# A change to a kernel

A Trainium2 kernel in Tile. Each change is traced through the code before it is run; then its result is given, and at the end why.

## The inputs

From the reference program:

~~~python
D_MODEL = 1024
BATCH = 1
SEQ = 2048
DEPTH = 1
CHUNK = 64
MEM_LEN = 256
FOX_HEADS = 8
FOX_HEAD_DIM = 64
FOX_WIDTH = FOX_HEADS * FOX_HEAD_DIM
POOL_WIDTH = D_MODEL - FOX_WIDTH
POOL_WINDOWS = (2, 4, 8, 16)
POOL_GROUPS = len(POOL_WINDOWS)
POOL_GROUP_DIM = POOL_WIDTH // POOL_GROUPS
IN_COLS = 3 * FOX_WIDTH + POOL_WIDTH + FOX_HEADS
MEM_HEADS = 4
MEM_HEAD_DIM = 128
MEM_WIDTH = MEM_HEADS * MEM_HEAD_DIM
D_FF = ((-(-8 * D_MODEL // 3) + 255) // 256) * 256
Q_BLOCK = 128
EPS = 1e-6
kernel_name = "fox_pool_hybrid_encoder"
_drawn_inputs = setup_inputs
def setup_inputs(seed: int = 0) -> dict:
    key = jax.random.key(seed)
    ks = jax.random.split(key, 24)
    f32 = jnp.float32
    D = D_MODEL
    def nrm(k, shape, fan_in):
        return jax.random.normal(k, shape, f32) * (fan_in ** -0.5)
    def gain(k, shape):
        return 1.0 + 0.05 * jax.random.normal(k, shape, f32)
    return {
        "x": jax.random.normal(ks[0], (BATCH, SEQ, D), f32),
        "mem": jax.random.normal(ks[1], (BATCH, MEM_LEN, D), f32),
        "g_mix": gain(ks[2], (DEPTH, D)),
        "w_in": nrm(ks[3], (DEPTH, D, IN_COLS), D),
        "b_forget": 3.0 + 0.5 * jax.random.normal(ks[4], (DEPTH, FOX_HEADS), f32),
        "g_q_fox": gain(ks[5], (DEPTH, FOX_HEAD_DIM)),
        "g_k_fox": gain(ks[6], (DEPTH, FOX_HEAD_DIM)),
        "w_pool": nrm(ks[7], (DEPTH, POOL_GROUPS, POOL_GROUP_DIM, POOL_GROUP_DIM), POOL_GROUP_DIM),
        "pool_scale": gain(ks[8], (DEPTH, POOL_WIDTH)),
        "w_out": nrm(ks[9], (DEPTH, D, D), D),
        "g_mem_q": gain(ks[10], (DEPTH, D)),
        "g_mem_kv": gain(ks[11], (DEPTH, D)),
        "w_mem_q": nrm(ks[12], (DEPTH, D, MEM_WIDTH), D),
        "w_mem_kv": nrm(ks[13], (DEPTH, D, 2 * MEM_WIDTH), D),
        "g_q_mem": gain(ks[14], (DEPTH, MEM_HEAD_DIM)),
        "g_k_mem": gain(ks[15], (DEPTH, MEM_HEAD_DIM)),
        "w_mem_out": nrm(ks[16], (DEPTH, MEM_WIDTH, D), MEM_WIDTH),
        "g_ffn": gain(ks[17], (DEPTH, D)),
        "w_gate_up": nrm(ks[18], (DEPTH, D, 2 * D_FF), D),
        "w_down": nrm(ks[19], (DEPTH, D_FF, D), D_FF),
    }
def setup_inputs(seed=0):
    import zlib
    import numpy as np
    out = dict(_drawn_inputs(seed))
    spreads = {}
    factors = {'g_q_fox': 6.075,
     'g_k_fox': 5.966,
     'g_mem_q': 8.0,
     'g_mem_kv': 8.0,
     'g_q_mem': 8.0,
     'g_k_mem': 8.0,
     'g_ffn': 8.0}
    for name, (base, spread) in spreads.items():
        noise = np.random.default_rng([zlib.crc32(name.encode()), seed]).standard_normal(out[name].shape)
        drawn = base * np.exp(spread * noise) if base else spread * noise
        out[name] = __import__('jax').numpy.asarray(drawn.astype(out[name].dtype))
    for name, factor in factors.items():
        out[name] = (out[name] * factor).astype(out[name].dtype)
    return out
~~~

## The kernel

This version passes the check below. Parts that the changes do not touch are left out, as marked.

~~~python
from contextlib import ExitStack
import concourse.bass as bass
import concourse.tile as tile
from concourse import mybir
from concourse.masks import make_identity
from concourse._compat import with_exitstack
F32 = mybir.dt.float32
F32R = mybir.dt.float32r
AF = mybir.ActivationFunctionType
ALU = mybir.AluOpType
AX = mybir.AxisListType
PSUM = bass.MemoryType.PSUM
DRAM = bass.MemoryType.DRAM
P = 128
S = 2048
D = 1024
KD = D // P
NT = S // P
# ... lines 19 to 24 left out
MH = 4
MW = MH * P
# ... lines 27 to 33 left out
def block_kernel(ctx: ExitStack, tc: tile.TileContext, x, xT, memT, cols, rows, w_qkvf, w_p, w_pool, w_out,
# ... lines 35 to 38 left out
    act, dve, pool, pe, sp = nc.scalar, nc.vector, nc.gpsimd, nc.tensor, nc.sync
    def opened(stack, name, bufs=1, **kw):
        return stack.enter_context(tc.tile_pool(name=name, bufs=bufs, reuse_waits="tile", **kw))
    def f(ap):
        return ap.bitcast(F32)
    def sub_hi(lo, src, hi, eng=None):
# ... lines 45 to 64 left out
    pscale, gq_mem, gk_mem = colt[:, 24:28], colt[:, 28:29], colt[:, 29:30]
# ... lines 66 to 88 left out
    mkvd = dr.tile([4, P, 1024], F32, name="mkvd")
# ... lines 90 to 95 left out
    B = 256
# ... lines 97 to 106 left out
    xp = opened(xstack, "xp", side="right")
    class Slots:
# ... lines 109 to 111 left out
        def take(self, dt):
            n = self.free.pop(0)
            return n, self.pl.tile(self.shape, dt, tag=f"{self.name}{n}", name=f"{self.name}{n}", bufs=1)
# ... lines 115 to 117 left out
    class Slot:
        def __init__(self, dt=F32):
            self.of = jobs_in[0]
            self.n, self.t = self.of.take(dt)
            self.v = self.t[:, :TB]
        def free(self):
            self.of.free.append(self.n)
    xsl = Slots(xp, [P, 2, B], "xl", 9)
    xlow = []
    def x_load(b, src=xTk, qs=range(4)):
        while len(xlow) > 4:
            xsl.free.append(xlow.pop(0))
        tiles = []
# ... lines 131 to 135 left out
    def x_split(tiles, part=None, qs=range(4)):
        for q in qs:
            n, raw = tiles[q]
            hi = xp.tile([P, 2, B], F32R, tag="xhi", name="xhi", bufs=8)
# ... lines 140 to 145 left out
            m, lo = xsl.take(F32R)
# ... lines 147 to 154 left out
    def split_gain(hi, lo, raw, gain):
        act.activation(hi, raw, AF.Copy, scale=gain)
        dve.scalar_tensor_tensor(out=lo, in0=raw, scalar=gain, in1=f(hi), op0=ALU.mult, op1=ALU.subtract)
    def split(hi, lo, raw, gain=None, eng=None):
        if gain is None:
            act.copy(hi, raw)
            sub_hi(lo, raw, hi, eng)
        else:
            split_gain(hi, lo, raw, gain)
# ... lines 164 to 169 left out
    def load_head_part(h, head, n):
        qs, kh, kl, cb = head
        m, ts = h % 4, slice(512 * n, 512 * (n + 1))
        sp.dma_start(f(qs[:, ts]), qkT[h // 4][n][m])
        for a in range(2):
            as_ = slice(a * DH, (a + 1) * DH)
            sp.dma_start(f(kh[as_, ts]), qkT[2 + h // 4][n][m, :DH])
            sp.dma_start(f(kl[as_, ts]), qkT[2 + h // 4][n][m, DH:])
# ... lines 178 to 187 left out
    head0, zs_home = [], hpa
    with xstack, in_order(EN.DVE, EN.Activation, EN.Pool, EN.SP):
        msmall = opened(xstack, "msmall", side="right")
# ... lines 191 to 278 left out
        for b in range(1, NB):
# ... lines 280 to 284 left out
            zs = [zpp.tile([P, 2, B], F32, tag="z", name="zp", bufs=4) for _ in range(2)]
# ... lines 286 to 294 left out
            stores.append(keep_p(b, zs, 1))
# ... lines 296 to 301 left out
        def project(i, j, hs, ls, ns):
            zps = {n: zpp.tile([P, ZB], F32, tag="z", name="zps", bufs=4) for n in ns}
            ts = slice(j * P, (j + 1) * P)
            for n in ns:
                sl = slice(n * ZB, (n + 1) * ZB)
# ... lines 307 to 349 left out
        def to_heads(i, zr, qs, queue=sp):
            for q in qs:
                st = stage("st")
                tp = tpp.tile([P, 4, P], F32, tag="tp", name="tp", bufs=3)
                for e in range(4):
                    pe.transpose(tp[:, e, :].bitcast(F32R),
                                 zr[:, 4 * q + e].rearrange("p a d -> p (a d)"), identr[:])
                act.copy(st[:], tp[:])
                queue.dma_start(qkT[q][i // 4][:, :, i % 4 * P:(i % 4 + 1) * P].rearrange("h p t -> p h t"), st[:])
        wpool, rbs, tails = [], {}, [small([P, HIS], f"tail{g}") for g in range(NG)]
        def pool_weights():
            raw = Slot()
            sp.dma_start(raw.v.rearrange("p (g c) -> p g c", g=NG), w_pool.rearrange("g c d -> c g d"))
            wpool.extend(Slot(F32R) for _ in range(2))
            split(wpool[0].v, wpool[1].v, raw.v)
            raw.free()
        def window_load(g, T):
            if g == 0:
                rbs[T] = Slot()
                sp.dma_start(rbs[T].v, rstdd[T].rearrange("t q -> (t q)").partition_broadcast(P))
            s = Slot()
# ... lines 371 to 373 left out
        def window(g, T, s):
            pT = s.t
            tt(quad(pT[:, HIS:]), quad(pT[:, HIS:]), rbs[T].v.rearrange("p (t q) -> p q t", q=4), ALU.mult)
            if g == NG - 1:
                rbs.pop(T).free()
# ... lines 379 to 385 left out
            for st in range(g + 1):
                sh = 1 << st
                lead = 2 * sh - 1
                nx = Slot()
                tt(nx.t[:, lead:], cur.t[:, lead:], cur.t[:, lead - sh:HIS + TB - sh], ALU.add)
                if cur is not s:
                    cur.free()
# ... lines 393 to 402 left out
            cur.free()
            return s
        def window_cast(s):
            mh = Slot(F32R)
            act.copy(mh.v, s.t[:, HIS:])
            return s, mh
        def window_rest(s, mh):
            ml = Slot(F32R)
            sub_hi(ml.v, s.t[:, HIS:], mh.v)
            s.free()
            return mh, ml
        def pooled(g, T, mx):
            ps = one_bank()
            gs = slice(g * P, (g + 1) * P)
            mm3(ps[:], (wpool[0].v[:, gs], wpool[1].v[:, gs]), tuple(m.v for m in mx), True, True)
            for m in mx:
                m.free()
            po = Slot()
            def rest():
                act.activation(po.v, ps[:], AF.Copy, scale=pscale[:, g:g + 1])
                pool.dma_start(poolT[T][g * P:(g + 1) * P, :], po.v)
                po.free()
            return rest
        def out_sums_load(n):
            k, cs = n // 2, slice(n % 2 * B, (n % 2 + 1) * B)
            r = [Slot() for _ in range(3)]
# ... lines 429 to 433 left out
        def out_sums(n, r):
            k, cs = n // 2, slice(n % 2 * B, (n % 2 + 1) * B)
            b11, b12 = r[0].v[:, :B], r[0].v[:, B:]
            b21, b22 = r[1].v[:, :B], r[1].v[:, B:]
            t3 = r[2].v[:, :B]
            tt(t3, b22, b12, ALU.subtract)
            tt(b12, b12, b11, ALU.subtract)
            tt(b22, b22, b12, ALU.subtract)
            tt(b21, b21, b22, ALU.subtract)
            for nm, v in (("t3", t3), ("t1", b12), ("t2", b22), ("t4", b21)):
                pool.dma_start(osum[nm][:, k, cs], v)
            for s in r:
# ... lines 446 to 453 stand in the diff
                               channel_multiplier=-1)
            pool.memset(cp[4], 0.0)
            yield
            flv = fl[:].rearrange("p h i -> p (h i)")
            dve.tensor_scalar(out=mn, in0=flv, scalar1=0.0, scalar2=None, op0=ALU.min)
            dve.scalar_tensor_tensor(out=e, in0=mn, scalar=2.0, in1=flv, op0=ALU.mult, op1=ALU.subtract)
            act.activation(e, e, AF.Exp)
# ... lines 461 to 465 left out
            tot, loc = both[:, :HN], both[:, HN:2 * HN]
            pe.matmul(tot, lhsT=ones[:], rhs=e, start=True, stop=True)
            pe.matmul(loc, lhsT=utri, rhs=e, start=True, stop=True)
            dve.tensor_copy(cp[3], tot)
            for i in range(1, NT):
                pool.tensor_tensor(out=car[:, :, i:i + 1], in0=car[:, :, i - 1:i], in1=tots[:, :, i - 1:i], op=ALU.add)
            yield
            dve.tensor_tensor(out=e, in0=loc, in1=cp[4], op=ALU.add)
            yield
            ctp = one_bank()
# ... lines 476 to 483 stand in the diff
        def load_kv(n):
            a, k = divmod(n, KD)
            s = Slot() if n < EARLY else None
            kvraw[n] = s, s.v if s else kvp.tile([P, MW], F32, tag="kr", name="kr", bufs=10)[:]
            sp.dma_start(kvraw[n][1], w_mem_kv[k * P:(k + 1) * P, a * MW:(a + 1) * MW])
        def split_kv(n):
            k = n % KD
            s, raw = kvraw.pop(n)
            if n < 2:
                hl = [Slot(F32R) for _ in range(2)]
                kvw[n] = tuple(h_.v for h_ in hl)
            else:
                t_ = kvp.tile([P, 2, MW], F32R, tag="kw", name="kw", bufs=7)
                kvw[n] = t_[:, 0], t_[:, 1]
            split(*kvw[n], raw, g_mem_kv[:, k:k + 1])
            if s:
                s.free()
        def kv(n):
            a, k = divmod(n, KD)
            for m in range(2):
                if k == 0:
                    kvb[a, m] = zpp.tile([P, MW], F32, tag="z", name=f"kv{m}{a}", bufs=4)
                mh, ml = x_part(xt, k)
                ms_ = slice(m * P, (m + 1) * P)
                mm3(kvb[a, m][:], (mh[:, ms_], ml[:, ms_]), kvw[n], k == 0, k == KD - 1)
# ... lines 509 to 515 left out
        LAST = NT - 1
        for b in range(NB):
            hs, ls = x_parts(xt)
            for j in range(2):
# ... lines 520 to 534 left out
                for n in range(4):
                    zps.update(project(i, j, hs, ls, (n,)))
# ... lines 537 to 541 left out
                    if mxs:
                        w, m = mxs.pop(0)
# ... lines 544 to 546 left out
                    if n == 0:
                        wins = [(w, window(w % NG, w // NG, pts.pop(w))) for w in averages(i)]
# ... lines 549 to 558 left out
                if "sums" in jobs:
                    out_sums(sums_at.index(i), jobs.pop("sums"))
# ... lines 561 to 566 left out
                if i == LAST - 2:
                    for s_ in wpool:
                        s_.free()
                if j == 0:
                    if b + 1 < NB:
                        x_split(xt)
                    else:
                        mpart = Slot()
                        x_split(xt, mpart)
        i = LAST
        cum = cumulated()
        next(cum)
        z, vq = slab(i % 2), slab(3)
# ... lines 580 to 588 stand in the diff
            for c in range(2):
# ... lines 590 to 598 stand in the diff
        next(cum)
        scaled(i, 1, z, zp1)
        split_kv(0)
        split_kv(1)
        zp0 = project(i, 1, hs, ls, (0,))[0]
        to_heads(i - 1, zr, range(4))
        was.close()
        kvp = opened(xstack, "kvp", side="right")
        scaled(i, 0, z, zp0)
        here[0] = kvp
# ... lines 609 to 620 stand in the diff
        hpb = opened(hps, "hpb")
        hpa, hpb = hpb, hpa
# ... lines 623 to 639 stand in the diff
        split_kv(10)
        kv(8)
        to_heads(LAST, zr, range(4), pool)
        mks, msk = ([Slot() for _ in range(2)] for _ in range(2))
        heads_of = lambda v: v.rearrange("p (h d) -> p h d", h=MH)
        for m in range(2):
# ... lines 646 to 652 stand in the diff
        for m in range(2):
            ms = small([P, MH], "mkms", 2)
            dve.tensor_reduce(out=ms[:], in_=heads_of(msk[m].v), axis=AX.X, op=ALU.add)
            rk.append(small([P, MH], "mkr", 2))
            rsqrt(rk[m][:], ms[:], 1.0 / P)
        split_kv(12)
        kv(10)
        split_kv(13)
        kv(11)
        for m in range(2):
            tt(heads_of(mks[m].v), heads_of(mks[m].v), rk[m][:].unsqueeze(2).to_broadcast([P, MH, P]), ALU.mult)
        split_kv(14)
# ... lines 665 to 689 stand in the diff
    SHARE = 8
    ob, first_pair = {}, {}
    pair_tiles = lambda p_: (8 * (p_ // 4) + p_ % 4, 8 * (p_ // 4) + p_ % 4 + 4)
    def load_part(raw, src, i):
        sp.dma_start(raw, src[i // 4][:, i % 4 * P:(i % 4 + 1) * P].rearrange("(k p) t -> p k t", p=P))
    def load_first_pair():
        v = hp.tile([P, NT, P], F32R, tag="v", name="v", bufs=2)
        raw = [f(v[:, 4 * n:4 * n + 4]) for n in range(2)]
        lo = hp.tile([P, 4, P], F32R, tag="cm", name="x12l", bufs=3)
        hi = hp.tile([P, 4, P], F32R, tag="cm", name="x12h", bufs=3)
        load_part(raw[0], catT, 0)
        load_part(raw[1], poolT, 0)
        first_pair["x11"] = v[:, 8:12], v[:, 12:16]
        first_pair["x12"] = hi[:], lo[:]
        return raw
    def split_first_pair(raw):
        for r, nm in zip(raw, ("x11", "x12")):
            hi, lo = first_pair[nm]
            act.copy(hi, r)
            sub_hi(lo, r, hi)
            first_pair[nm] = tuple(t_.rearrange("p k t -> p (k t)") for t_ in (hi, lo))
    def load_first_second(raw):
# ... lines 712 to 714 left out
        first_pair["raw"] = [r.rearrange("p k t -> p (k t)") for r in (raw[0], x21, raw[1])]
    with ExitStack() as c0:
# ... lines 717 to 723 left out
        def later(n, fn):
            due.append([n, fn])
# ... lines 726 to 731 left out
        def score_items(unit):
# ... lines 733 to 737 left out
            for q in range(4):
# ... lines 739 to 741 left out
                unit["rows"].append(s)
# ... lines 743 to 747 left out
                for c in range(b + 1):
                    w = min(512, n - 512 * c)
                    wn = max(256, w)
                    cs = slice(512 * c, 512 * c + w)
# ... lines 752 to 757 left out
                    if c == b:
                        ng = mx[:, 4:5] if b else mx[:, 0:1]
                        if b:
                            later(3, lambda mx=mx, ng=ng: dve.tensor_reduce(out=ng, in_=mx[:, :b + 1], axis=AX.X,
                                                                             op=ALU.min))
                        def expo(s=s, l=l, q=q, ng=ng, n=n, g=0):
                            w2 = min(1024, n - 1024 * g)
                            sl = slice(1024 * g, 1024 * g + w2)
                            act.activation(s[:, sl], s[:, sl], AF.Exp, bias=ng, scale=-1.0, accum_out=l[:, q, g:g + 1])
                        later(EX, expo)
                        if n > 1024:
                            later(EX + X2, lambda expo=expo: expo(g=1))
                    yield True
            later(EX + X2 + INV, lambda: inverse(unit))
        def inverse(unit):
# ... lines 773 to 778 left out
            later(BACK, lambda: inverse_back(unit))
# ... lines 780 to 783 left out
        def finish(unit, acc):
# ... lines 785 to 788 left out
            later(SCALE, lambda: scale(unit, fo))
# ... lines 790 to 795 left out
        def value_items(unit):
# ... lines 797 to 813 left out
            for j in range(nk):
                q0 = max(0, j - 4 * b)
                qa = min(q0, 2)
                tp = tps.tile([P, 512], F32, tag="tp", name="tp", bufs=3)
                for q in range(q0, 4):
                    pe.transpose(tp[:, q * P:(q + 1) * P], unit["rows"][q][:, j * P:(j + 1) * P], ident[:])
                ph = tpool.tile([P, 512], F32R, tag="ph", name="ph", bufs=5)
                pl = tpool.tile([P, 512], F32R, tag="pl", name="pl", bufs=5)
                if qa < q0:
                    for t_ in (ph, pl):
                        pool.memset(f(t_[:, qa * P:q0 * P]), 0.0)
                sl = slice(q0 * P, 512)
                nchunk[0] += 1
                lag = LAG
                if nchunk[0] % SHARE == 0 and 0 < j < nk - 4:
                    lag += 2
                    pf = tpool.tile([P, 512], F32, tag="pf", name="pf", bufs=2)
                    act.copy(pf[:], tp[:])
                    pool.tensor_tensor(out=ph[:], in0=pf[:], in1=ones[:, 0:1].to_broadcast([P, 512]), op=ALU.mult)
                    sub_hi(pl[:], pf[:], ph[:], pool)
                else:
                    act.copy(ph[:, sl], tp[:, sl])
                    sub_hi(pl[:, sl], tp[:, sl], ph[:, sl])
                wait.append([lag, (j, qa, ph, pl)])
# ... lines 838 to 842 left out
            later(2, drain)
        heads = {0: (*head0, v0)}
        units = [dict(u=(h, b)) for h in range(H) for b in range(NT // 4)]
        def halves(pl):
            t_ = [slab(n, pl, F32R) for n in range(4)]
            return [(t_[n // 4][:, n % 4 * 512:(n % 4 + 1) * 512], t_[2 + n // 4][:, n % 4 * 512:(n % 4 + 1) * 512])
                        for n in range(8)]
        def load_out_quarters():
            parts = halves(hpa)
            for n, (hi, lo) in enumerate(parts):
                ob[("b11", "b21")[n // 4], n % 4] = hi, lo
                def load(n=n, hi=hi, lo=lo):
                    raw = spool.tile([P, 512], F32, tag="s0", name="wor", bufs=4)
                    sp.dma_start(raw[:], w_out[n * P:(n + 1) * P, :512])
                    later(14, lambda: split(hi, lo, raw[:], eng=pool))
                later(4 + 4 * n, load)
        def load_out_sums():
            parts = halves(hpb)
            for c in range(4):
                nm = ("t2", "t1")[c // 2]
                raw = spool.tile([P, 1024], F32, tag="s1", name="wos", bufs=4)
# ... lines 864 to 870 stand in the diff
                if b == (1 if h else 2) and h + 1 < H:
                    heads[h + 1] = load_head(h + 1, (hpa, hpb)[(h + 1) % 2])
                if b == 3 and h + 1 < H:
                    heads[h + 1] += (load_values(h + 1),)
                elif h + 1 == H and b == 3:
                    load_out_quarters()
                un["head"] = heads[h]
                yield from score_items(un)
            raw = load_first_pair()
            later(9, lambda: split_first_pair(raw))
            later(16, lambda: load_first_second(raw))
# ... lines 882 to 885 left out
        with in_order(EN.DVE, EN.Activation, EN.SP):
            sg, vg = all_scores(), all_values()
            lead, more = 0, True
            while True:
                if more and lead < LEAD:
                    n = next(sg, None)
                    more = n is not None
                    lead += more
                else:
                    n = next(vg, None)
# ... lines 896 to 899 left out
            while due:
                tick()
    def turn(bank, src, n, hi, lo, gain=None):
        for q in range(0, n, 4):
            tp = bank()
            for e_ in range(4):
                pe.transpose(tp[:, e_], src[:, q + e_], ident[:])
            if gain is None:
                act.copy(hi(q), tp[:])
                sub_hi(lo(q), tp[:], hi(q))
            else:
                act.activation(hi(q), tp[:], AF.Copy, scale=gain)
                dve.scalar_tensor_tensor(out=lo(q), in0=tp[:], scalar=gain, in1=f(hi(q)), op0=ALU.mult,
# ... lines 913 to 916 left out
    SLABS = ("s2", "s1", "x11", "x12")
    NK = NF // 2
    wsum = [{f"t{n}": dr.tile([P, FT], F32, name=f"wt{n}k{k}") for n in range(1, 5)} for k in range(NK)]
    act_sum = [[{f"s{n}": dr.tile([P, FT], F32, name=f"as{n}k{k}p{p_}") for n in range(1, 5)} for k in range(NK)]
               for p_ in range(2)]
    late_d = {op: [dr.tile([P, FT], F32, name=f"{op}d{j}") for j in range(4)] for op in ("s3", "s4")}
    ops = {}
    def slab_op(op):
        n = SLABS.index(op)
        hi, lo = (slab(2 * (n % 2) + c, (hpa, hpb)[n // 2], F32R) for c in range(2))
        ops[op] = [(hi[:, j * FT:(j + 1) * FT], lo[:, j * FT:(j + 1) * FT]) for j in range(4)]
    def token_ops(ps_, j, raw, names, eng=dve):
        x11, x12, x21, x22 = raw
        for n, x_ in enumerate(raw):
            sp.dma_start(x_, hTd[2 * ps_ + n // 2][j + 4 * (n % 2)])
        tt = lambda o, p_, q_, op, e_=dve: e_.tensor_tensor(out=o, in0=p_, in1=q_, op=op)
        def put(nm, v):
            if nm in names:
                split(*ops[nm][j], v)
            elif nm in late_d:
                pool.dma_start(late_d[nm][j][:], v)
        put("x11", x11)
        put("x12", x12)
        put("x22", x22)
        tt(x22, x21, x22, ALU.add)
        tt(x21, x11, x21, ALU.subtract, eng)
        yield
        tt(x11, x22, x11, ALU.subtract)
        put("s2", x11)
        put("s1", x22)
        put("s3", x21)
        tt(x12, x12, x11, ALU.subtract, eng)
        put("s4", x12)
        yield
    LATE = 4
    def turn_normed(i, q, hn, tp, st):
        for e_ in range(4):
            pe.transpose(tp[:, e_], hn[:, e_ * P:(e_ + 1) * P], ident[:])
        dve.tensor_tensor(out=st[:], in0=tp[:], in1=gffn[:, q:q + 4].unsqueeze(2).to_broadcast([P, 4, P]), op=ALU.mult)
# ... lines 956 to 960 left out
    def word_pair():
        if not places:
            places.extend(range(8))
        t_ = pair_place(places.pop(0))
        return t_[:, 0], t_[:, 1]
    def weights_raw(t, pl, tag):
        raw = pl.tile([P, KD, 2, P], F32, tag=tag, name="graw", bufs=2 if tag == "v" else 1)
        sp.dma_start(raw[:], w_gu[t].rearrange("p (k a c) -> p k a c", k=KD, a=2))
        return raw
    def weight_ops(raw):
# ... lines 971 to 974 left out
        def put(nm, v):
            w[nm] = hi, lo = word_pair()
            split(quad(hi), quad(lo), v)
        sub = lambda o, p_, q_: dve.tensor_tensor(out=o, in0=p_, in1=q_, op=ALU.subtract)
        put("b11", b[0, 0])
        put("b21", b[1, 0])
# ... lines 981 to 984 left out
        put("t2", t2)
        put("t1", t1)
        sub(b[0, 1], b[1, 1], b[0, 1])
        put("t3", b[0, 1])
        sub(b[1, 0], b[1, 0], t2)
        put("t4", b[1, 0])
        put("b22", b[1, 1])
        return w
    wwp = opened(hps, "wwp")
    wdp = opened(hps, "wdp")
    more_places = []
    def pair_place(n):
        return (wwp if n < 8 else more_places[-1]).tile([P, 2, 512], F32R, tag=f"ww{n}", name=f"ww{n}", bufs=1)
    wq = {}
    h1s, qd = {}, {}
    def query(i, h1, junk, hT, ms, r, bank=lambda: tpm.tile([P, 4, P], F32, tag="tp", name="tp2", bufs=2)):
# ... lines 1001 to 1015 left out
    def tile_place(i, pl):
        h1s[i] = (f(pair_place(7)[:]).rearrange("p a c -> p (a c)") if i % 6 == 2 else
# ... lines 1018 to 1028 left out
    tp_bank = lambda: tpm.tile([P, 4, P], F32, tag="tp", name="tp2", bufs=2)
    def transposed(src, n, hi, lo, gain=None, bank=tp_bank):
        turn(bank, src, n, hi, lo, gain)
    def query_norm(ps, r, hTh, hTl):
        for k in range(KD):
            mm3(ps, (hTh[:, k], hTl[:, k]), wq[k], k == 0, k == KD - 1)
        mq = hp.tile([P, MH, P], F32, tag="cm", name="mq", bufs=3)
        act.activation(mq[:].rearrange("p h d -> p (h d)"), ps, AF.Copy, scale=r)
        sq = hp.tile([P, MH, P], F32, tag="cm", name="mqsq", bufs=3)
        act.activation(sq[:], mq[:], AF.Square)
        ms4 = stat.tile([P, MH], F32, tag="ms4", name="ms4", bufs=2)
        dve.tensor_reduce(out=ms4[:], in_=sq[:], axis=AX.X, op=ALU.add)
        r4 = stat.tile([P, MH], F32, tag="r4", name="r4", bufs=2)
        rsqrt(r4[:], ms4[:], 1.0 / P)
        pool.tensor_tensor(out=mq[:], in0=mq[:], in1=r4[:].unsqueeze(2).to_broadcast([P, MH, P]), op=ALU.mult)
        return mq
    def query_t(mq, bank=tp_bank):
        mqt = pair_place(4)[:].rearrange("p a (h t) -> p a h t", h=MH)
        mqh, mql = mqt[:, 0], mqt[:, 1]
        transposed(mq[:], MH, lambda q: mqh, lambda q: mql, gqm[:], bank)
        return mqh, mql
    mk = []
    def softmax(scs, pm, mqh, mql):
        nh = MH // len(scs)
        sc = [s_[:, h] for s_ in scs for h in range(nh)]
        for h in range(MH):
            mm3(sc[h], (mqh[:, h], mql[:, h]), (mk[0][:, h], mk[1][:, h]), True, True)
        ng = stat.tile([P, MH], F32, tag="ng4", name="ng4", bufs=2)
        for n, s_ in enumerate(scs):
            dve.tensor_reduce(out=ng[:, n * nh:(n + 1) * nh], in_=s_, axis=AX.X, op=ALU.max, negate=True)
        l4 = stat.tile([P, MH], F32, tag="l4", name="l4", bufs=2)
        for h in range(MH):
            act.activation(pm[:, h], sc[h], AF.Exp, bias=ng[:, h:h + 1], scale=1.0, accum_out=l4[:, h:h + 1])
        dve.reciprocal(l4[:], l4[:])
        pool.tensor_tensor(out=pm[:], in0=pm[:], in1=l4[:].unsqueeze(2).to_broadcast([P, MH, MEM]), op=ALU.mult)
        return pm
    with ExitStack() as c0:
# ... lines 1066 to 1068 left out
        more_places.append(oap)
        ring, rings = [], []
        def out_place():
            if not ring:
                ring.extend(range(11))
                if len(rings) == 4:
                    ring[7], ring[10] = 10, 7
                rings.append(0)
            t_ = pair_place(ring.pop(0))
            return t_[:, 0], t_[:, 1]
        def out_weights(nm):
            if nm == "t3":
                t_ = wdp.tile([P, 4, 512], F32, tag="wd", name="wor", bufs=1)
                raw = [t_[:, 2 * n:2 * n + 2] for n in range(2)]
            else:
                raw = [f(pair_place(n + (5 if nm == "t4" else 7))[:]) for n in range(2)]
            for n, r in enumerate(raw):
                sp.dma_start(r, w_out[FOXW + n * B:FOXW + (n + 1) * B, 512:].rearrange("(k p) c -> p k c", p=P)
                             if nm == "b22" else osum[nm][:, 2 * n:2 * n + 2])
                for k in range(2):
                    t_ = obp.tile([P, 2, 512], F32R, name=f"o{nm}{2 * n + k}")
                    ob[nm, 2 * n + k] = t_[:, 0], t_[:, 1]
                    split(t_[:, 0], t_[:, 1], r[:, k])
        def pair_raw(p_):
            v = hp.tile([P, 4, 512], F32, tag="v", name="praw", bufs=2)
            raw = [v[:, n] for n in range(4)]
            if p_ == 0:
                load_part(raw[1].rearrange("p (k t) -> p k t", k=4), poolT, pair_tiles(0)[0])
                x11, x21, x22 = first_pair.pop("raw")
                return (x11, raw[1], x21, x22), raw[2], (raw[0], raw[3])
# ... lines 1099 to 1104 stand in the diff
            x = {}
            tt = lambda o, a_, b_, op: dve.tensor_tensor(out=o, in0=a_, in1=b_, op=op)
# ... lines 1107 to 1117 stand in the diff
            put("s2", s2)
            put("s1", s1)
            put("s3", s3)
            put("x22", x22)
            tt(x12, x12, s2, ALU.subtract)
            put("s4", x12)
            return x
        def product_o(ps, xop, wop, first):
            for k in range(4):
                cs = slice(k * P, (k + 1) * P)
# ... lines 1128 to 1139 left out
            pool.dma_start(h1d[i][:, a * 512:(a + 1) * 512], o[:])
        def three_banks(p_, name):
            return [ops_.tile([P, 512], F32, tag=f"ob{3 * (p_ % 2) + n}", name=name, bufs=1)[:] for n in range(3)]
        def earlier_1(x_, banks, tiles, o12):
            product_o(banks[0], x_["x22"], "t4", False)
            ended(begun(banks[0], tiles[1], 0), None, tiles[1], 0)
        def earlier_2(x_, banks, tiles, o12):
# ... lines 1147 to 1157 stand in the diff
                cur = pair_ops(p_, *raw)
# ... lines 1159 to 1164 stand in the diff
                product_o(a, cur["x11"], "b11", True)
                o11 = begun(a, i, 0, o_[0])
                if prev and not last:
                    earlier_1(*prev)
                product_o(c, cur["x12"], "b21", True)
                ended(o11, c, i, 0)
                if last:
                    for n, (hi, lo) in enumerate(halves(hpa)):
                        wq[n] = hi, lo
                        raw = hp.tile([P, 512], F32, tag="cm", name="wqr", bufs=3)
                        sp.dma_start(raw[:], w_mem_q[n * P:(n + 1) * P, :])
                        split(hi, lo, raw[:], g_mem_q[:, n:n + 1])
                    earlier_1(*prev)
                    queries[0]()
                if prev:
                    earlier_2(*prev)
# ... lines 1181 to 1186 left out
                prev = cur, (a, b), (i, i2), o12
            queries.extend(early_query(i) for i in (1, 2))
            mkv = [pair_place(n)[:].rearrange("p a c -> p (a c)") for n in range(4)]
            for n in range(4):
                sp.dma_start(f(mkv[n]), mkvd[n])
            mk.extend(t_.rearrange("p (h m) -> p h m", h=MH) for t_ in mkv[:2])
            banks = three_banks(NP, "qbk")
            queries[1]()
            mqd, qtd, pmd = {}, {}, {}
            mqd[0] = query_norm(banks[0], *qd.pop(0))
            earlier_1(*prev)
            mqd[1] = query_norm(banks[0], *qd.pop(1))
            qtd[0] = query_t(mqd.pop(0))
            pm0 = f(pair_place(6)[:]).rearrange("p a (h m) -> p (a h) m", m=MEM)
            pmd[0] = softmax([b_.rearrange("p (h m) -> p h m", m=MEM) for b_ in banks[1:]], pm0, *qtd.pop(0))
            queries[2]()
            earlier_2(*prev)
            qtd[1] = query_t(mqd.pop(1))
    with mstack, ExitStack() as c0:
# ... lines 1206 to 1214 left out
        def weights_tm(pm, pTh, pTl, j):
            ts = slice(j * P, (j + 1) * P)
            transposed(pm[:].rearrange("p h (m t) -> p (h m) t", m=2), 2 * MH,
                       lambda q: pTh[:].rearrange("p h m t -> p (h m) t")[:, q:q + 4, ts],
                       lambda q: pTl[:].rearrange("p h m t -> p (h m) t")[:, q:q + 4, ts])
        def mem_values(pTh, pTl):
            moh, mol = (pair_place(n)[:].rearrange("p a (h t) -> p (a h) t", t=B) for n in (5, 6))
            for h2 in range(2):
                mo = bigp.tile([P, 2, B], F32, tag="mo", name="mops", bufs=2)
                for e_ in range(2):
                    h = 2 * h2 + e_
                    hs_ = slice(h * P, (h + 1) * P)
                    for m in range(2):
                        mm3(mo[:, e_], (mvh[:, m, hs_], mvl[:, m, hs_]), (pTh[:, h, m], pTl[:, h, m]), m == 0, m == 1)
# ... lines 1229 to 1231 left out
        def mem_out(i, h1, mo, a):
            ts = slice((i % 2) * P, (i % 2 + 1) * P)
            as_ = slice(a * 512, (a + 1) * 512)
            ps = bigp.tile([P, 512], F32, tag="mm", name="mmps", bufs=2)
            for k in range(MH):
                mm3(ps[:], (mo[0][:, k, ts], mo[1][:, k, ts]), (wm[k, a][0][:], wm[k, a][1][:]),
                    k == 0, k == MH - 1)
            dve.tensor_tensor(out=h1[:, as_], in0=ps[:], in1=h1[:, as_], op=ALU.add)
            if a == 1:
                pool.dma_start(h2d[i][:], h1)
                if i >= NT - LATE:
# ... lines 1243 to 1251 left out
        def ffn_turn(i):
            hn = hns.pop(i)
            for q in range(0, KD, 4):
                turn_normed(i, q, hn[:, q * P:(q + 4) * P], tpm.tile([P, 4, P], F32, tag="tp", name="tp2", bufs=2),
# ... lines 1256 to 1260 left out
        tokens = lambda n: [next(todo, None) for _ in range(n)]
        with in_order(EN.SP):
            pts, mod, wm = {}, {}, {}
            mvh, mvl = (t_.rearrange("p (m c) -> p m c", m=2) for t_ in mkv[2:])
            for i in (4, 3):
                tile_place(i, h1p)
            for n in range(2, NT + 1):
                if n < NT:
                    mqd[n] = query_norm(bigp.tile([P, 512], F32, tag="mm", name="mmps", bufs=2)[:], *qd.pop(n))
                if n - 5 in hns and n < NT:
                    ffn_turn(n - 5)
                if 5 <= n + 3 < NT:
                    tile_place(n + 3, h1p)
                i = n - 3
                if i % 2 == 1 and 0 <= i < NT:
                    mod[i // 2] = mem_values(*pts.pop(i // 2))
                if n == NT - 1:
                    for op in SLABS:
                        slab_op(op)
                if n == NT:
                    head_raw = weights_raw(0, wdp, "wd")
                if n >= NT - 1:
                    tokens(1)
                i = n - 1
                if 0 <= i < NT:
                    pmd[i] = ptp.tile([P, MH, MEM], F32, tag="pm", name="pm", bufs=2)
                    softmax([bigp.tile([P, MH, MEM], F32, tag="sc", name="scps", bufs=1)[:]], pmd[i][:], *qtd.pop(i))
                i = n - 2
                if 0 <= i < NT:
                    if i % 2 == 0:
                        pts[i // 2] = [ptp.tile([P, MH, 2, B], F32R, tag=t, name=t, bufs=1) for t in ("pTh", "pTl")]
                    weights_tm(pmd.pop(i), *pts[i // 2], i % 2)
                if n >= NT - 1:
                    tokens(1)
                i = n - 4
                if 0 <= i < NT:
                    mem_out(i, h1s[i], mod[i // 2], 0)
                if n + 1 < NT:
                    tile_query(n + 1)
                i = n - 4
                if 0 <= i < NT:
                    mem_out(i, h1s.pop(i), mod[i // 2], 1)
                if n < NT:
                    bank = {"bank": lambda: bigp.tile([P, 4, P], F32, tag="mm", name="tp4", bufs=2)} if n < 4 else {}
                    qtd[n] = query_t(mqd.pop(n), **bank)
                if n < 4:
                    a = n - 2
                    for h in range(MH):
                        wm[h, a] = hi, lo = [w4.tile([P, 512], F32R, name=f"wm{h}{a}{c}") for c in "hl"]
                        raw = hp.tile([P, 512], F32, tag="cm", name="wmr", bufs=3)
                        sp.dma_start(raw[:], w_mem_out[h * P:(h + 1) * P, a * 512:(a + 1) * 512])
                        split(hi[:], lo[:], raw[:])
                if n >= NT - 1:
                    tokens(1)
            out_mem = lambda i, a: mem_out(i, h1s[i], mod[i // 2], a)
            out_mem(NT - 3, 0)
            tokens(1)
            weights_tm(pmd.pop(NT - 1), *pts[NT // 2 - 1], 1)
            out_mem(NT - 3, 1)
            ffn_turn(NT - 5)
            mod[NT // 2 - 1] = mem_values(*pts.pop(NT // 2 - 1))
# ... lines 1322 to 1324 left out
            for i in range(NT - 2, NT):
                for a in range(2):
                    out_mem(i, a)
    with hps, ExitStack() as c0:
# ... lines 1329 to 1332 left out
        OPS = ("x11", "x12", "s2", "s1", "s3", "s4", "x22")
        def late_ops():
            for op in ("s4", "s3", "x22"):
                ops[op] = [tuple(fb.tile([P, FT], F32R, tag=f"{op}{c}{j}", name=f"{op}{c}{j}", bufs=1)[:]
                                 for c in "hl") for j in range(4)]
# ... lines 1338 to 1377 left out
        def act_sums(ps_, k, blocks, names):
            to = lambda nm: act_sum[ps_][k][nm]
            for nm in names:
                p_, q_, op = dict(s3=("a11", "a21", ALU.subtract), s1=("a21", "a22", ALU.add),
# ... lines 1382 to 1389 left out
        def gate_up(ps_, between, follow, head, turned=0):
            prev = None
            blocks = {}
            for t in range(NF + 1):
# ... lines 1394 to 1444 left out
                prev = cur
        def down(ps_, between):
# ... lines 1447 to 1457 left out
            for n, (xs, wsrc, banks, begins, to) in enumerate(products):
# ... lines 1459 to 1472 left out
                def take(j, fresh):
                    o = outs[to][j]
                    dve.tensor_tensor(out=o, in0=ps[j], in1=o, op=ALU.add)
                    if not fresh or to == "21":
                        rows_, cs = place(j)
                        pool.dma_start(out[rows_, cs], o)
# ... lines 1479 to 1560 left out
def kernel(**inputs):
# ... lines 1562 to 1565 left out
    for name, a in _laid_out(inputs).items():
        arrays[f"in_{name}_dram"] = a
        args.append(nc.dram_tensor(f"in_{name}_dram", a.shape, mybir.dt.from_np(a.dtype), kind="ExternalInput").ap())
    args.append(nc.dram_tensor("out_0_dram", (S, D), F32, kind="ExternalOutput").ap())
# ... lines 1570 to 1573 left out
~~~

## The check

Each version is built for the chip and then run in the instruction-level simulator with its race detector on. The run must end, and the outputs must be finite and agree with the reference within bounds. A version can fail by a data race, a semaphore race, a deadlock, NaN or inf, wrong values, a read of memory that it has not written, or a refusal by the build. The simulator fills memory that was never written with NaN and refuses most reads of bytes that still belong to an earlier tile. Tile gives a tile its slot at its first write; tiles of one tag take their slots in the order in which the code first writes them, while other ready work may be reordered; a deadlock over slots is found when the kernel is built.

## Change 1, to the kernel above

~~~diff
--- before.py
+++ after.py
@@ -446,8 +446,8 @@
                 s.free()
         def cumulated():
             HN = H * NT
-            sa, sb = Slot(), Slot()
-            cp = [sa.t[:, n * HN:(n + 1) * HN] for n in range(4)] + [sb.t[:, :HN]]
+            ct = msmall.tile([P, 5, HN], F32, name="ct")
+            cp = [ct[:, n] for n in range(5)]
             utri, e, mn = cp[:3]
             tots, car = (t_.rearrange("p (h i) -> p h i", h=H) for t_ in cp[3:])
             pool.affine_select(out=utri, in_=ones[:], pattern=[[1, P]], compare_op=ALU.is_ge, fill=0.0, base=0,
@@ -476,8 +476,6 @@
             pe.transpose(ctp[:, :P], e, ident[:])
             dve.tensor_copy(mn, ctp[:, :P])
             sp.dma_start(cd[:], mn)
-            sa.free()
-            sb.free()
             yield
         kvraw, kvw, kvb = {}, {}, {}
         EARLY = 6
@@ -580,9 +578,9 @@
         zp3 = project(i, 1, hs, ls, (3,))[3]
         scaled(i, 3, z, zp3)
         gates(i, z)
+        next(cum)
         norm_heads(*st_)
         zr = split_heads(*st_)
-        next(cum)
         zp2 = project(i, 1, hs, ls, (2,))[2]
         ssp = one_bank()
         for m in range(2):
@@ -590,9 +588,9 @@
                 pe.matmul(ssp[:, m:m + 1], lhsT=mpart.v[:, c * B + m * P:c * B + (m + 1) * P], rhs=ones[:, 0:1], start=c == 0,
                           stop=c == 1)
         mms, mr = (msmall.tile([P, 2], F32, name=n) for n in ("mms", "mr"))
-        next(cum)
         dve.tensor_copy(mms[:], ssp[:, :2])
         rsqrt(mr[:], mms[:])
+        next(cum)
         scaled(i, 2, z, zp2)
         split_v(i, z, vq)
         zp1 = project(i, 1, hs, ls, (1,))[1]
@@ -609,12 +607,11 @@
         jobs_in[0] = Slots(kvp, [P, TB], "kl", 4)
         kv(0)
         split_kv(2)
+        next(cum)
         st_, rest = norms(z, vq)
         split_kv(3)
         rest()
         kv(1)
-        next(cum)
-        next(cum)
         split_kv(4)
         split_kv(5)
         lstack.close()
@@ -623,17 +620,18 @@
         for n in range(EARLY, 2 * KD):
             load_kv(n)
         head0.extend(load_head(0, hpa, range(2)))
+        kv(2)
+        kv(3)
+        next(cum)
         load_gates(0, head0[3])
         load_head_part(0, head0, 2)
-        kv(2)
-        kv(3)
         split_kv(6)
         kv(4)
         split_kv(7)
         norm_heads(*st_)
+        split_kv(8)
         zr = split_heads(*st_)
         kv(5)
-        split_kv(8)
         kv(6)
         split_kv(9)
         kv(7)
@@ -646,7 +644,6 @@
             act.activation(mks[m].v, kvb[0, m][:], AF.Copy, scale=mr[:, m:m + 1])
         for m in range(2):
             act.activation(msk[m].v, mks[m].v, AF.Square)
-        load_head_part(0, head0, 3)
         split_kv(11)
         kv(9)
         rk = []
@@ -665,25 +662,34 @@
         kv(12)
         split_kv(15)
         kv(13)
-        mkv = [kvp.tile([P, 1024], F32R, name=f"mkv{n}") for n in range(4)]
-        mkh, mkl = (t_[:].rearrange("p (h m) -> p h m", h=MH) for t_ in mkv[:2])
-        mvh, mvl = (t_[:].rearrange("p (m c) -> p m c", m=2) for t_ in mkv[2:])
+        while len(xlow) > 4:
+            xsl.free.append(xlow.pop(0))
+        def words():
+            hi, lo = xp.tile([P, 2, B], F32R, tag="xhi", name="mkh", bufs=8), xsl.take(F32R)[1]
+            return (t_[:].rearrange("p a t -> p (a t)") for t_ in (hi, lo))
+        mkt = [[None] * 2 for _ in range(4)]
+        for n in (0, 2):
+            for m in range(2):
+                mkt[n][m], mkt[n + 1][m] = words()
         for m in range(2):
             tp = tpp.tile([P, MH, P], F32, tag="tp", name="tp", bufs=3)
             for h in range(MH):
                 pe.transpose(tp[:, h], mks[m].v[:, h * P:(h + 1) * P], ident[:])
-            ms_ = slice(m * P, (m + 1) * P)
-            split_gain(mkh[:, :, ms_], mkl[:, :, ms_], tp[:], gk_mem)
+            split_gain(mkt[0][m], mkt[1][m], tp[:].rearrange("p h t -> p (h t)"), gk_mem)
+        for n in range(2):
+            for m in range(2):
+                sp.dma_start(mkvd[n].rearrange("p (h m t) -> p h m t", h=MH, m=2)[:, :, m],
+                               f(mkt[n][m]).rearrange("p (h t) -> p h t", h=MH))
         for n in range(14, 16):
             kv(n)
-        for n in range(2):
-            pool.dma_start(mkvd[n], f(mkv[n][:]))
-        for m in range(2):
-            split_gain(mvh[:, m], mvl[:, m], kvb[1, m][:], mr[:, m:m + 1])
-        for n in range(2, 4):
-            pool.dma_start(mkvd[n], f(mkv[n][:]))
         hp = opened(hps, "hp")
         v0 = load_values(0)
+        for m in range(2):
+            split_gain(mkt[2][m], mkt[3][m], kvb[1, m][:], mr[:, m:m + 1])
+        for n in range(2, 4):
+            for m in range(2):
+                sp.dma_start(mkvd[n][:, m * 512:(m + 1) * 512], f(mkt[n][m]))
+        load_head_part(0, head0, 3)
     LEAD, LAG = 22, 3
     EX, X2, INV = 7, 2, 2
     BACK, SCALE = 22, 12
@@ -864,7 +870,7 @@
                 sp.dma_start(raw[:].rearrange("p (k c) -> p k c", k=2), osum[nm][:, 2 * (c % 2):2 * (c % 2) + 2])
                 for n in range(2 * c, 2 * c + 2):
                     ob[nm, n % 4] = hi, lo = parts[n]
-                    later(11 + 3 * n, lambda hi=hi, lo=lo, v=raw[:, n % 2 * 512:(n % 2 + 1) * 512]: split(hi, lo, v))
+                    later(10 + 3 * n // 2, lambda hi=hi, lo=lo, v=raw[:, n % 2 * 512:(n % 2 + 1) * 512]: split(hi, lo, v))
         def all_scores():
             for un in units:
                 h, b = un["u"]
@@ -1099,6 +1105,14 @@
             for n, r in enumerate(raw):
                 load_part(r.rearrange("p (k t) -> p k t", k=4), (catT, poolT)[n % 2], pair_tiles(p_)[n // 2])
             return raw, hp.tile([P, 512], F32, tag="cm", name="s1r", bufs=3)[:], (raw[0], raw[2])
+        ready = {}
+        def pair_first(x11, x12):
+            done = []
+            for src in (x11, x12):
+                hl = out_place()
+                split(*hl, src)
+                done.append(hl)
+            return done
         def pair_ops(p_, parts, s1, free):
             x11, x12, x21, x22 = parts
             s2, s3 = free
@@ -1107,11 +1121,10 @@
             def put(nm, src):
                 x[nm] = out_place()
                 split(*x[nm], src)
-            if p_:
-                put("x11", x11)
-                put("x12", x12)
+            if p_ == 0:
+                x.update(first_pair)
             else:
-                x.update(first_pair)
+                x["x11"], x["x12"] = ready.pop(p_) if p_ in ready else pair_first(x11, x12)
             tt(s1, x21, x22, ALU.add)
             tt(s3, x11, x21, ALU.subtract)
             tt(s2, s1, x11, ALU.subtract)
@@ -1147,11 +1160,11 @@
             product_o(banks[1], x_["s4"], "b22", False)
             ended(o12, banks[1], tiles[0], 1)
         with in_order(EN.SP):
-            prev, NP = None, NT // 2
+            prev, NP, ahead = None, NT // 2, {}
             for p_ in range(NP):
                 last = p_ == NP - 1
                 i, i2 = pair_tiles(p_)
-                raw = pair_raw(p_)
+                raw = ahead.pop(p_) if p_ in ahead else pair_raw(p_)
                 o_ = x_rows(i, 0), x_rows(i, 1, "oh", 2), x_rows(i2, 1)
                 if p_ == 0:
                     out_weights("t3")
@@ -1159,6 +1172,8 @@
                 if last:
                     queries = [early_query(0)]
                 if p_ == 0:
+                    ahead[1] = pair_raw(1)
+                    ready[1] = pair_first(*ahead[1][0][:2])
                     out_weights("t4")
                     out_weights("b22")
                 a, b, c = three_banks(p_, "obk")
~~~

### Trace

1. Hunks in order.
 - `cumulated`: its scratch moves from two Slots to `ct`, an msmall tile of [P, 5, 128] F32, and the two frees go.
 - `next(cum)` calls move; `load_gates`, `load_head_part(0, head0, 2)` and `(…, 3)`, and `split_kv(8)` move.
 - The `mkv` tiles in kvp become four "xhi" and four `xsl` tiles, stored to `mkvd` by SP in halves; `hp` is opened earlier.
 - The delay of the `wos` splits goes from `11 + 3 * n` to `10 + 3 * n // 2`.
 - Pair 1's raw load and its x11/x12 splits run ahead of `out_weights("t4")`, touching tags "v", "ww5" and "ww6".

2. `ct`. HN = 8·16 = 128, so `ct[:, n]` is [P, 128], the shape of the old slices. `cp[3:]` gives `tots` and `car`. `pool.memset(cp[4], 0.0)` writes `car` and `dve.tensor_copy(cp[3], tot)` writes `tots` before the Pool adds. `mn` takes `ctp[:, :P]`, 128 columns. All five are SBUF, so the Pool operands are legal. The growth is 5·128·4 = 2560 bytes per partition. In the later kvp phase 4·4096 bytes of `mkv` leave. The total before kvp opens cannot be formed, since the pools' sizes are left out. Two fewer Slots are taken, so `free.pop(0)` cannot run short because of this.

3. Does the generator still run to its end? Old calls: one at the start, one after `split_heads`, one before the `mms` copy, one before `scaled(i, 1, …)`, two after `kv(1)`: six. New calls: the start, after `gates(i, z)`, after `rsqrt(mr…)`, before `scaled(i, 1, …)`, after `split_kv(2)`, after `kv(3)`: six. Step two reads `fl`, and the call follows `gates(i, z)`. The sixth writes `sp.dma_start(cd[:], mn)`, and `load_gates(0, head0[3])` now comes after it in the code. The read therefore still follows the write.

4. The sixth call now falls after `lstack.close()`. Does it touch what closed? It uses `e` and `mn` in msmall, opened in xstack, which still stands, plus `ident`, used again in later phases. `ctp` comes from `one_bank()`, whose pool is in left-out lines. Nothing printed puts it in lstack, and zpp and tpp are still used afterwards by `kv` and `to_heads`. That part rests unseen.

5. `split_kv(8)` is earlier on in-order DVE and Activation. Tag "kw" has 7 buffers and first serves n = 2, so n = 2..8 are exactly seven and n = 8 waits for no `kv`. "kr" has 10 buffers for n = 6..15. No new wait arises.

6. `words()`. Are four xsl slots free? `x_load` trims xlow to 4 and takes four raw slots. The left-out part of `x_split` evidently returns each raw slot and records each low, given the pool of 9. After the memory's split xlow would hold 4 old lows and 4 memory lows, with one slot free. The added loop pops the oldest four, giving 5 free for 4 takes. The memory lows, still read by `kv(14)` and `kv(15)`, stay. "xhi" has 8 buffers: 4 hold the memory, and the other 4 belonged to the last token block, whose last projection is `project(i, 1, hs, ls, (0,))`, earlier in the code. For these buffers the splits on in-order engines wait for those finished matmuls.

7. Shapes and layout. A slot [P, 2, 256] viewed as "p (a t)" is [P, 512]. `tp[:].rearrange("p h t -> p (h t)")` is also 512. The `split_gain` subtract has one PSUM tensor input, `tp`, and SBUF `f(hi)`, so the limit of one PSUM tensor input on VectorE holds. For keys the store goes to column h·256 + m·128 + t, which the reader's "p (h m)" with 256 memory rows expects. For values it goes to m·512 + c, as "p (m c)" expects. n = 0, 1 are high and low; n = 2, 3 likewise. All four rows of `mkvd` are covered.

8. Do the values' splits hold something up? `kvb[1, m]` is complete after `kv(15)`, which precedes them. SP runs `load_values(0)`, the stores, then `load_head_part(0, head0, 3)`. None of these feeds `kv(15)`. The last quarter of part 3 in `qkT` comes from `to_heads(LAST, zr, range(4), pool)`, earlier. The wait closes.

9. The `later` delay: n = 0 gives 10 and n = 7 gives 20, formerly 11 and 32. Could a split on the in-order engines precede work that it needs? The call of `load_out_sums` is left out. If it follows the last scores, at most LEAD = 22 value items remain: 16 of (7, 3) and 6 of (7, 2). The 1024-wide "s1" rows, apparently those of b = 1, are then already transposed, and head 7's score reads of hpb are issued. Nothing printed shows the shorter delay crossing a needed instruction.

10. Pair 1's raw load. "v" has 2 buffers: the tile of `load_first_pair`, which holds pair 0's x11 halves, and `pair_raw(0)`. The third waits for one of them to be released; the first's release needs `product_o(a, cur["x11"], "b11", True)` of pair 0, later in the code. SP is in order here, and that product needs b11 and a bank, nothing behind this DMA on SP. It can run, so the load can follow.

11. Ring places. `pair_ops(0)` takes five: s2, s1, s3, x22, s4 in places 0..4. `pair_first` for pair 1 takes 5 and 6. The next call, `out_weights("t4")`, uses `pair_place(n + 5)`, tags ww5 and ww6 with one buffer each. Is that a slot deadlock? The t4 loads on SP now wait for pair 1's x11 and x12 to be released, and their last readers are pair 1's b11 and b21 products.

12. Following it: in code order pair 1 has the b11 product, then `earlier_1(*prev)`, which needs t4, then `product_o(c, cur["x12"], "b21", True)`. The second t4 half in ww6 needs that last product, so strict code order on TensorE would be a cycle. The b21 product needs x12 (already loaded and split), b21 weights, and bank ob5, which `three_banks(1)` uses for the first time. It does not accumulate into the bank of `earlier_1`, banks[0] = ob0. So it is ready ahead, ww6 is released, and t4 then b22 load.

13. Pair 1's s2 and s1 take 7 and 8, after b22's raw tiles. Neither is needed by the b11 or b21 product. Pair 1's x_rows are behind b22 on SP and serve only `begun` and the like. The sequence of places is unchanged (5 and 6 are still pair 1's x11 and x12), so the later swap of 7 and 10 meets the same uses.

14. Data of pair 1: `ahead[1][0][:2]` is catT and poolT of the first tile, x11 and x12. The splits read them before `pair_ops(1)` overwrites `raw[0]` as s2, and Tile tracks that dependency. `ready.pop(1)` yields two (hi, lo) tuples. For p_ = 0 `x.update(first_pair)` runs after "raw" was popped in `pair_raw(0)`.

15. Weighing: no certain fault was found. The riskiest access is t4's raw tile in ww6, behind pair 1's x12. It is taken to close because step 12 takes TensorE as free and `product_o(c, cur["x12"], "b21", True)` as depending on nothing behind it. Residual risks are that reordering (deadlock), the 2560 bytes in msmall, and the unseen pool of `one_bank`. The forecast is a pass.

Verdict before the run: it passes the check (chance of passing: 70 in 100).

### Result

The version deadlocked.

~~~text
DeadlockException: Deadlock detected!
Tile ww6_11754 (needed by I-11762, InstDMACopy from kernel.py::1092) is waiting for a slot of tag 'ww6' (without tag= or offset=, a tile's tag is its name) of pool 'wwp' (bufs=1); all of that tag's slots are held by ww6_11750.
If the tiles on a line above must be live at the same time, raise bufs= for their tag or give some of them another tag.
  line 1585, in kernel: with tile.TileContext(nc) as tc:
~~~

## Trying a fix

The message names `ww6_11754`, wanted by the copy I-11762 of line 1092, and `ww6_11750`, which holds the only slot. Pair 0 takes places 0 to 4, so the new `pair_first` puts pair 1's x11 and x12 in ww5 and ww6. `out_weights("t4")` then asks for the same two. Its second raw tile waits until pair 1's b21 product has read x12. In the code that product follows `earlier_1(*prev)`, which needs t4, and step 12 relied on it overtaking. The build did not reach that release; the message does not show what held the product back. The lines set off are `ready[1] = pair_first(...)` ahead of t4. A repair can give t4 places not yet in use: b22 has 7 and 8, so 9 and 10 remain, and the early splits stay ahead.

~~~diff
--- before.py
+++ after.py
@@ -1088,5 +1088,5 @@
                 raw = [t_[:, 2 * n:2 * n + 2] for n in range(2)]
             else:
-                raw = [f(pair_place(n + (5 if nm == "t4" else 7))[:]) for n in range(2)]
+                raw = [f(pair_place(n + (9 if nm == "t4" else 7))[:]) for n in range(2)]
             for n, r in enumerate(raw):
                 sp.dma_start(r, w_out[FOXW + n * B:FOXW + (n + 1) * B, 512:].rearrange("(k p) c -> p k c", p=P)
~~~

Places 9 and 10 are first written by t4's loads, so those loads wait for no product, and b22 follows in 7 and 8. Pair 1's s3 and x22 then wait only for t4's splits. No tag or size is added. The remaining risks are a later fault hidden by this one, the larger msmall, the earlier `hp`, and the shortened `later` delays. A pass is likelier than not. Chance of passing: 73 in 100.

The patched version passed the check.

The pass confirms that moving t4's raw tiles to places 9 and 10 cures the fault and keeps the early splits; nothing is given up except that pair 1's s3 and x22 follow t4. The change's other hunks were not tested alone, nor run on a chip. The forecast's "those loads wait for no product" holds for their slots; on SP they follow pair 1's raw load, which waits for one of the two "v" tiles.

## Why change 1 failed

The rule that decides the case is that tiles of one tag are first written in code order, so with `bufs=1` the later tile waits for the earlier one's last reader. Other ready work may be reordered, but `in_order`, whose definition is in a left-out line, always lists `EN.PE`, so TensorE keeps the written order: `earlier_1`, which reads t4, before the b21 product.

Before the change, t4's tiles were first in `ww5` and `ww6` and needed only their own splits to be released. Pair 1's x11 and x12 came after them, in `pair_ops(1)`.

On a chip. The build stops while the instructions are being ordered, so no program exists and nothing reaches a chip.

The trace in hindsight. Step 12 went wrong. Step 11 had found the collision on `ww5` and `ww6`, and step 12 wrote out the cycle, then dismissed it: "This block opens `in_order(EN.SP)` only, so TensorE work may be reordered." That was false: `in_order`, in a left-out line, is `tc.manual_schedule(engines={EN.PE, *more})`, so TensorE too keeps the written order here. The rule given with the check says only that ready work may be reordered.

The printed order was reason to distrust it, and a release that relies on a later product overtaking an earlier one should have counted against a pass. Step 15 named this very access and still called it closed.

Step 10 is also incomplete: the first "v" tile holds raw halves that `pair_ops(0)` reads, so its release waits for those as well as for the b11 product.

To carry over. When a change first-writes a tile of a one-buffer tag earlier than another tile of that tag, follow the new holder to its last reader in code order, and count a cycle as a likely deadlock if that reader stands behind work needing the waiting tile on an engine that `tc.manual_schedule` keeps in the written order. Before relying on a reordering, read which engines the region lists.
